# A change to a kernel

A Trainium2 kernel in raw Bass. Each change is traced through the code before it is run; then its result is given, and at the end why.

## The inputs

From the reference program:

~~~python
D_MODEL = 1024
BATCH = 1
SEQ = 1024
DEPTH = 1
HEAD_DIM = 64
NSA_HEADS = 8
NSA_KV = 2
SWA_HEADS = 8
SWA_KV = 2
SWA_WINDOW = 128
NSA_CMP_LEN = 32
NSA_CMP_STRIDE = 16
NSA_CMP_HIDDEN = 4 * HEAD_DIM
NSA_SEL_LEN = 64
NSA_TOP_N = 16
NSA_WINDOW = 512
BLOCK_Q = 128
SEL_Q_BLOCK = 64
D_FF = 4 * D_MODEL
LN_EPS = 1e-5
NEG_INF = -1e30
FORCE_SCORE = 1e9
NSA_Q = NSA_HEADS * HEAD_DIM
NSA_KVW = NSA_KV * HEAD_DIM
SWA_Q = SWA_HEADS * HEAD_DIM
SWA_KVW = SWA_KV * HEAD_DIM
IN_SIZES = (NSA_Q, NSA_KVW, NSA_KVW, NSA_KVW, NSA_KVW, NSA_KVW, NSA_KVW, 3 * NSA_HEADS, SWA_Q, SWA_KVW, SWA_KVW, D_MODEL, D_MODEL)
IN_COLS = sum(IN_SIZES)
kernel_name = "nsa_swa_sink_hybrid_deepnorm"
_drawn_inputs = setup_inputs
def setup_inputs(seed: int = 0) -> dict:
    key = jax.random.key(seed)
    ks = jax.random.split(key, 18)
    beta = (8.0 * DEPTH) ** -0.25
    def nrm(k, shape, scale):
        return jax.random.normal(k, shape, jnp.float32) * scale
    return {
        "x": nrm(ks[0], (BATCH, SEQ, D_MODEL), 1.0),
        "w_in": nrm(ks[1], (DEPTH, D_MODEL, IN_COLS), D_MODEL ** -0.5),
        "cmp_pos_k": nrm(ks[2], (DEPTH, NSA_CMP_LEN, HEAD_DIM), 0.02),
        "cmp_w1_k": nrm(ks[3], (DEPTH, NSA_CMP_LEN, HEAD_DIM, NSA_CMP_HIDDEN), (NSA_CMP_LEN * HEAD_DIM) ** -0.5),
        "cmp_w2_k": nrm(ks[4], (DEPTH, NSA_CMP_HIDDEN, HEAD_DIM), NSA_CMP_HIDDEN ** -0.5),
        "cmp_pos_v": nrm(ks[5], (DEPTH, NSA_CMP_LEN, HEAD_DIM), 0.02),
        "cmp_w1_v": nrm(ks[6], (DEPTH, NSA_CMP_LEN, HEAD_DIM, NSA_CMP_HIDDEN), (NSA_CMP_LEN * HEAD_DIM) ** -0.5),
        "cmp_w2_v": nrm(ks[7], (DEPTH, NSA_CMP_HIDDEN, HEAD_DIM), NSA_CMP_HIDDEN ** -0.5),
        "sink_logits": nrm(ks[8], (DEPTH, SWA_HEADS), 0.5),
        "w_branch_a": nrm(ks[9], (DEPTH, NSA_Q, D_MODEL), beta * NSA_Q ** -0.5),
        "w_branch_b": nrm(ks[10], (DEPTH, SWA_Q, D_MODEL), beta * SWA_Q ** -0.5),
        "w_out": nrm(ks[11], (DEPTH, D_MODEL, D_MODEL), beta * D_MODEL ** -0.5),
        "ln1_g": 1.0 + nrm(ks[12], (DEPTH, D_MODEL), 0.02),
        "ln1_b": nrm(ks[13], (DEPTH, D_MODEL), 0.02),
        "w_up": nrm(ks[14], (DEPTH, D_MODEL, D_FF), D_MODEL ** -0.5),
        "w_down": nrm(ks[15], (DEPTH, D_FF, D_MODEL), beta * D_FF ** -0.5),
        "ln2_g": 1.0 + nrm(ks[16], (DEPTH, D_MODEL), 0.02),
        "ln2_b": nrm(ks[17], (DEPTH, D_MODEL), 0.02),
    }
def setup_inputs(seed=0):
    import zlib
    import numpy as np
    out = dict(_drawn_inputs(seed))
    spreads = {}
    factors = {'cmp_pos_k': 8.0,
     'cmp_w1_k': 8.0,
     'cmp_w2_k': 7.933,
     'cmp_pos_v': 8.0,
     'cmp_w1_v': 3.642,
     'sink_logits': 8.0,
     'ln1_g': 2.774,
     'ln2_g': 8.172,
     'ln2_b': 8.219,
     'ln1_b': 6.667}
    for name, (base, spread) in spreads.items():
        noise = np.random.default_rng([zlib.crc32(name.encode()), seed]).standard_normal(out[name].shape)
        drawn = base * np.exp(spread * noise) if base else spread * noise
        out[name] = __import__('jax').numpy.asarray(drawn.astype(out[name].dtype))
    for name, factor in factors.items():
        out[name] = (out[name] * factor).astype(out[name].dtype)
    return out
~~~

## The kernel

This version passes the check below. Parts that the changes do not touch are left out, as marked.

~~~python
from contextlib import ExitStack
import numpy as np
import concourse.bass as bass
from concourse import mybir
F32 = mybir.dt.float32
F32R = mybir.dt.float32r
ALU = mybir.AluOpType
ACT = mybir.ActivationFunctionType
P = 128
SEQ = 1024
D_MODEL = 1024
HEAD_DIM = 64
HEADS = 8
KV = 2
R = HEADS // KV
CMP_LEN = 32
CMP_STRIDE = 16
CMP_HIDDEN = 4 * HEAD_DIM
SWA_WINDOW = 128
NSA_WINDOW = 512
D_FF = 4 * D_MODEL
LN_EPS = 1e-5
MASKED = 2.0 ** 100
ALPHA = 2.0 ** 0.25
QB = SEQ // P
KT = D_MODEL // P
HALF = 512
CB = 64
CT = CMP_LEN * HEAD_DIM // P
BRANCHES = 3
CHUNK = 2
CHUNKS = D_FF // (CHUNK * P)
KVW = KV * HEAD_DIM
COL_QA = 0
COL_KC = HEADS * HEAD_DIM
COL_VC = COL_KC + KVW
COL_KS = COL_VC + KVW
COL_VS = COL_KS + KVW
COL_KW = COL_VS + KVW
COL_VW = COL_KW + KVW
COL_GA = COL_VW + KVW
COL_QB = COL_GA + BRANCHES * HEADS
COL_KB = COL_QB + HEADS * HEAD_DIM
COL_VB = COL_KB + KVW
COL_GATE_A = COL_VB + KVW
COL_GATE_B = COL_GATE_A + D_MODEL
SLOPES = [2.0 ** (-8.0 * (i + 1) / (2 * HEADS)) for i in range(2 * HEADS)]
PT_RING = 4
LEAD = 2
GELU_IN = (2.0 / np.pi) ** 0.5
def at_least(engine, sem, count):
    if not (isinstance(count, int) and count <= 0):
        engine.wait_ge(sem, count)
def attention_units():
    units, step, part, seg, block = [], 0, 0, 0, 0
    for kind, g, qb in ([("swa", g, qb) for g in range(KV) for qb in range(QB)]
                        + [(kind, g, qb) for g in range(KV) for qb in range(QB) for kind in ("slc", "wc")]):
# ... lines 58 to 80 left out
        for segs in u["parts"]:
# ... lines 82 to 88 left out
        step += u["last_of_step"]
        units.append(u)
    return units, step, seg, block
def attention_order(units):
    order = [("part", units[0], i) for i in range(len(units[0]["parts"]))]
    for u, after in zip(units, units[1:] + [None]):
        parts = after["parts"] if after else []
        items = [((i + 0.5) / len(u["blocks"]), 1, "block", u, i) for i in range(len(u["blocks"]))]
        items += [((i - LEAD) / max(1, len(parts) - LEAD), 0, "part", after, i) for i in range(len(parts))]
        order += [x[2:] for x in sorted(items, key=lambda x: x[:2])]
    return [(place, *item) for place, item in enumerate(order)]
def in_turn(order, lags):
    work = []
    for place, kind, u, i in order:
        work += [(place + lag, n, what, u, i) for n, (what, (of, lag)) in enumerate(lags.items()) if of == kind]
        if kind == "part" and i == 0 and u["first_of_step"] and "stage" in lags:
            work.append((place + lags["stage"][1], -1, "stage", u, 0))
        if kind == "block" and i == len(u["blocks"]) - 1 and u["last_of_step"] and "outputs" in lags:
            work.append((place + lags["outputs"][1], -1, "outputs", u, 0))
    return [x[2:] for x in sorted(work, key=lambda x: x[:2])]
def layer(nc, x, w_in, pos_k, w1_k, w2_k, pos_v, w1_v, w2_v, sinks, w_branch_a, w_branch_b, w_out,
          ln1_g, ln1_b, w_up, w_down, ln2_g, ln2_b, out):
    ctx = ExitStack()
    kb_ = 1024
    base = 16512
    def sb(name, at, shape, dt=F32):
        return nc.alloc_sbuf_tensor_at(name, shape, dt, offset=base + int(at * kb_))
    def sem(name):
        return ctx.enter_context(nc.semaphore(name))
    ident = sb("ident", 0, [P, P])
    sink_row = sb("sink_row", 0.5625, [P, HEADS])
    sink_neg = sb("sink_neg", 0.59375, [P, HEADS])
# ... lines 121 to 128 left out
    qb_ = sb("qb", 18, [P, 4, SEQ])
# ... lines 130 to 140 left out
    t_cmp = sb("t_cmp", 66, [P, QB, CB])
    p_slc = sb("p_slc", 68, [P, R, SEQ])
    p_wc = sb("p_wc", 84, [P, R, NSA_WINDOW + 2 * P])
    p_swa = [sb(f"p_swa{i}", 84 + 4 * i, [P, R, 2 * P]) for i in range(2)]
    pt_hi = [sb(f"pt_hi{i}", 96 + 4 * i, [P, R, P], F32R) for i in range(PT_RING)]
    pt_lo = [sb(f"pt_lo{i}", 98 + 4 * i, [P, R, P], F32R) for i in range(PT_RING)]
    q_st = [sb(f"q_st{i}", 112 + 2 * i, [P, R, P], F32R) for i in range(2)]
    o_sum = sb("o_sum", 116, [P, R, P])
    m_neg = sb("m_neg", 118, [P, 2, 8])
    row_l = sb("row_l", 118.25, [P, 2, 8])
    row_s = sb("row_s", 118.375, [P, 2, 8])
    sink_e = sb("sink_e", 118.5, [P, 2, 8])
    wo_hi = sb("wo_hi", 58, [P, KT, D_MODEL], F32R)
    wo_lo = sb("wo_lo", 90, [P, KT, D_MODEL], F32R)
    hh = sb("hh", 58, [P, KT, SEQ], F32R)
# ... lines 156 to 162 left out
    for i, what in enumerate(("slc", "win", "swa")):
# ... lines 164 to 191 left out
    k_hi["cmp"] = sb("k_hi_cmp", 202, [P, KV, CB], F32R)
    k_lo["cmp"] = sb("k_lo_cmp", 202.5, [P, KV, CB], F32R)
    v_hl["cmp"] = sb("v_hl_cmp", 203, [P, 1, KV, 2 * HEAD_DIM], F32R)
    gate = sb("gate", 204, [P, QB, BRANCHES * HEADS])
    wb_lo = sb("wb_lo", 202, [P, KT, P], F32R)
    ps = ctx.enter_context(nc.psum_tensor("ps", [P, 8, HALF], F32))
    def wide(bank):
        return ps[:, bank:bank + 2, :].rearrange("p a b -> p (a b)")
    def score_row(part):
        b = score_bank[part]
        return ps[:, b:min(b + 2, SCORE_BANKS), :].rearrange("p a b -> p (a b)")
    def tiles(bank):
        return ps[:, bank:bank + 2, :].rearrange("p a (b c) -> p (a b) c", c=P)
    TURN, OUT_BANK = (4, 5, 6), 7
    HIDDEN_BANK, SMALL_BANK = 6, 7
    Y_A, Y_B = 4, 6
# ... lines 208 to 242 left out
    consts_done = sem("consts_done")
    q_hi_ready = sem("q_hi_ready")
    q_lo_ready = sem("q_lo_ready")
    scores_done = sem("scores_done")
    row_max = sem("row_max")
    exp_done = sem("exp_done")
    sink_exp = sem("sink_exp")
    scale_step = sem("scale_step")
    scale_ready = sem("scale_ready")
    probs_ready = sem("probs_ready")
    probs_turned = sem("probs_turned")
    pt_hi_ready = sem("pt_hi_ready")
    pt_lo_ready = sem("pt_lo_ready")
    values_done = sem("values_done")
    o_low_ready = sem("o_low_ready")
    o_ready = sem("o_ready")
# ... lines 259 to 293 left out
    units, STEPS, SEGS, BLOCKS = attention_units()
# ... lines 295 to 298 left out
        before = [last_unit_of[b] for b in shares if b in last_unit_of]
        u["buffer_free"] = max((b["block0"] + len(b["blocks"]) for b in before), default=0)
        last_unit_of[u["buffer"]] = u
    parts_of = [sum(len(u["parts"]) for u in units if u["step"] <= step) for step in range(STEPS)]
    q_free = [0, 0] + parts_of[:STEPS - 2]
    SCORE_BANKS = 4
    score_bank, scores_free, holds, at_bank = [], [], [0] * SCORE_BANKS, 0
    for u in units:
        for p in u["parts"]:
            banks = -(-max(s["score0"] + s["keys"] for s in p) // HALF)
            at_bank += at_bank % banks
            score_bank.append(at_bank % SCORE_BANKS)
            scores_free.append(max(holds[score_bank[-1]:score_bank[-1] + banks]))
            holds[score_bank[-1]:score_bank[-1] + banks] = [p[-1]["number"] + 1] * banks
            at_bank += banks
    order = attention_order(units)
    def probs(u):
        return {"swa": p_swa[u["step"] % 2], "slc": p_slc, "wc": p_wc}[u["kind"]]
    def slope(u, s):
        return float(SLOPES[(0 if u["kind"] == "swa" else HEADS) + R * u["g"] + s["r"]])
    def query_scale(u, r):
        return float(np.float32(-HEAD_DIM ** -0.5 / slope(u, {"r": r})))
    def table(u, s):
        if s["what"] == "cmp":
            return t_cmp[:, u["qb"], :]
        t = {"slc": t_slc, "win": t_win, "swa": t_swa}[s["what"]]
        return t[:, s["table0"]:s["table0"] + s["keys"]]
    def heads_out(u):
        return qb_ if u["kind"] == "swa" else qa
    N_BEFORE_MERGE = 17
    W_COLS = {0: COL_KC, 1: COL_VC, 10: COL_KS, 11: COL_VS, 12: COL_KW, 13: COL_VW, 14: COL_KB, 15: COL_VB,
              16: COL_GA}
    GATE_USE = (9, 8)
    UP_USE = (GATE_USE[0] + KT, GATE_USE[1] + KT)
    ROW_OUT = KT // 2
    def columns(w, col):
        return w[0, :, bass.ds(col, P)].rearrange("(k p) c -> p k c", p=P)
    block = ctx.enter_context(nc.Block())
    @block.sync
    def _(sp):
        def load_x(n, slot, tile, loaded, used):
            at_least(sp, used[slot], n)
            sp.dma_start(x_raw[slot][:, :], x[0, bass.ds(tile * P, P), :]).then_inc(loaded[slot], 16)
        def load_w(slot, n, src):
            at_least(sp, w_lo_ready[slot], n)
            sp.dma_start(w_raw[slot][:, :, :], src).then_inc(w_loaded[slot], 16)
        def load_row(slot, n, src):
            at_least(sp, row_lo_ready[slot], n)
            sp.dma_start(row_raw[slot][:, :], src).then_inc(row_loaded[slot], 16)
# ... lines 348 to 356 left out
        for kind, w1 in enumerate((w1_k, w1_v)):
# ... lines 358 to 376 left out
        def load_branches(j):
            for half, w in enumerate((w_branch_a, w_branch_b)):
                sp.dma_start(wb_raw[:, 4 * half:4 * half + 4, :], columns(w, j * P)).then_inc(wb_loaded, 16)
# ... lines 380 to 422 left out
    def _(pool):
# ... lines 424 to 429 left out
        for kind in range(2):
# ... lines 431 to 439 left out
        for kind in range(2):
            for g in range(KV):
                seq = kcs[2 * kind + g][:, :].rearrange("p (c t two) -> p two t c", t=CT // 2, two=2)
                for late in range(2):
                    rows = slice(late * CT // 2, (late + 1) * CT // 2)
                    pos = posT[:, kind * CT + late * CT // 2:kind * CT + (late + 1) * CT // 2]
                    pool.tensor_tensor(cx[kind][:, rows, g, 0:CB - 1], seq[:, 0, :, late:late + CB - 1],
                                       pos.unsqueeze(2).to_broadcast([P, CT // 2, CB - 1]),
                                       ALU.add).then_inc(cx_ready, 1)
        pool.wait_ge(product_done[0], GATE_USE[0])
        pool.iota(t_swa[:, :], [[-1, 2 * P]], base=P, channel_multiplier=1,
# ... lines 451 to 464 left out
        for t, width in ((t_swa, 2 * P), (t_win, NSA_WINDOW + P)):
            pool.affine_select(out=t[:, :], in_=t[:, :], pattern=[[1, width]], compare_op=ALU.is_gt,
                               fill=MASKED, base=0, channel_multiplier=-1).then_inc(masks_ready, 1)
        for u in units:
            p = probs(u)
            for part, segs in enumerate(u["parts"]):
                pool.wait_ge(scale_ready, u["part0"] + part + 1)
                for s in segs:
                    row = p[:, s["r"], s["at"]:s["at"] + s["keys"]]
                    pool.tensor_scalar(row, row, row_s[:, u["number"] % 2, s["column"]:s["column"] + 1], 1.0,
                                       ALU.mult, ALU.mult).then_inc(probs_ready, 1)
        for j in range(KT):
            pool.wait_ge(gated, j * 2 + 2)
            pool.tensor_tensor(merged[:, j, :], sg_a[:, :], sg_b[:, :], ALU.add).then_inc(merged_ready, 1)
        def norm_affine(t, count, done):
            pool.wait_ge(normed, count + 1)
            pool.tensor_tensor(acc[:, t, :], acc[:, t, :], ln_g[:, :], ALU.mult).then_inc(ln_scaled, 1)
            pool.wait_ge(ln_scaled, count + 1)
            pool.tensor_tensor(acc[:, t, :], acc[:, t, :], ln_b[:, :], ALU.add).then_inc(ln_done, 1)
        pool.wait_ge(ln_in, 32)
        for t in range(QB):
            norm_affine(t, t, ln_done)
        for t in range(QB):
            pool.wait_ge(h_turned, t + 1)
            pool.tensor_scalar(acc[:, t, :], acc[:, t, :], ALPHA, 1.0, ALU.mult, ALU.mult).then_inc(residual_ready, 1)
        with pool.Fori(0, CHUNKS) as c:
            for slot in range(CHUNK):
                pool.wait_ge(relu_ready[slot], c + 1)
                pool.wait_ge(ul_ready[slot], c + 1)
                pool.tensor_tensor(usq[slot][:, :], relu[slot][:, :], relu[slot][:, :],
                                   ALU.mult).then_inc(usq_ready[slot], 1)
        pool.wait_ge(ln_in, 64)
        for t in range(QB):
            norm_affine(t, t + QB, ln_done)
    @block.scalar
    def _(act):
        def split_x(n, slot, tile):
            act.wait_ge(x_turned[slot], n + 1)
            act.activation(xh[:, :, bass.ds(tile * P, P)], tiles(4 + 2 * slot), ACT.Copy).then_inc(xh_ready[slot], 1)
        def split_w(slot, n):
            act.wait_ge(w_loaded[slot], (n + 1) * 16)
            at_least(act, product_done[slot], n)
            act.activation(w_hi[slot][:, :, :], w_raw[slot][:, :, :], ACT.Copy).then_inc(w_hi_ready[slot], 1)
# ... lines 508 to 516 left out
        for g in range(KV):
            rows = slice(g * HEAD_DIM, (g + 1) * HEAD_DIM)
            act.activation(kcs[g][0:HEAD_DIM, :], wide(0)[rows, :], ACT.Copy).then_inc(kc_ready, 1)
            act.activation(kcs[g][HEAD_DIM:P, 0:SEQ - 1], wide(0)[rows, 1:SEQ],
                           ACT.Copy).then_inc(kc_ready if g == 0 else product_taken[0], 1)
        with act.Fori(0, 4) as j:
            split_w(1, j + 1)
# ... lines 524 to 530 left out
        def keys_high(what, slot, n):
            act.wait_ge(product_done[slot], n + 1)
            for g in range(KV):
                rows = slice(g * HEAD_DIM, (g + 1) * HEAD_DIM)
                for to in range(2):
                    act.activation(k_hi[what][to * HEAD_DIM:(to + 1) * HEAD_DIM, g, :], wide(2 * slot)[rows, :],
                                   ACT.Copy).then_inc(kv_hi_ready, 1)
        def values_high(what, i):
            act.wait_ge(v_turned, i + 1)
            for g in range(KV):
                act.activation(v_hl[what][:, :, g, 0:HEAD_DIM], tiles(4)[:, :, g * HEAD_DIM:(g + 1) * HEAD_DIM],
                               ACT.Copy).then_inc(v_hi_ready, 1)
        def values_out(dst, slot, n):
            act.wait_ge(product_done[slot], n + 1)
            act.activation(dst[:, :], wide(2 * slot), ACT.Copy).then_inc(product_taken[slot], 1)
# ... lines 546 to 567 left out
        act.wait_ge(v_turned, 4)
        act.activation(gate[:, :, :], tiles(4)[:, :, 0:BRANCHES * HEADS], ACT.Sigmoid).then_inc(gate_ready, 1)
        def stage_queries(u):
            step = u["step"]
            at_least(act, scores_done, q_free[step])
            for r in range(R):
                rows = slice((r % 2) * HEAD_DIM, (r % 2 + 1) * HEAD_DIM)
                act.activation(q_st[step % 2][rows, r, :],
                               heads_out(u)[rows, 2 * u["g"] + r // 2, u["qb"] * P:(u["qb"] + 1) * P],
                               ACT.Copy, scale=query_scale(u, r)).then_inc(q_hi_ready, 1)
        def exps(u, part):
            p = probs(u)
            for s in u["parts"][part]:
                n = u["number"] % 2
                c = s["column"]
                act.wait_ge(row_max, s["number"] + 1)
                row = p[:, s["r"], s["at"]:s["at"] + s["keys"]]
                act.activation(row, row, ACT.Exp, scale=-1.0, bias=m_neg[:, n, c:c + 1],
                               accum_out=row_l[:, n, c:c + 1]).then_inc(exp_done, 1)
            if u["kind"] == "swa":
                for s in u["parts"][part]:
                    n, c = u["number"] % 2, s["column"]
                    h = R * u["g"] + s["r"]
                    act.activation(sink_e[:, n, c:c + 1], sink_row[:, h:h + 1], ACT.Exp,
                                   bias=m_neg[:, n, c:c + 1]).then_inc(sink_exp, 1)
        def turned_high(u, i):
            t = u["block0"] + i
            rows = CB if u["blocks"][i][0] == "cmp" else P
            act.wait_ge(probs_turned, t + 1)
            at_least(act, values_done, t - PT_RING + 1)
            act.activation(pt_hi[t % PT_RING][0:rows, :, :], ps[0:rows, TURN[t % 3], :].rearrange("p (r q) -> p r q", r=R),
                           ACT.Copy).then_inc(pt_hi_ready, 1)
        def outputs_low(u):
            act.wait_ge(values_done, u["block0"] + len(u["blocks"]))
            at_least(act, o_ready, 2 * u["step"])
            act.activation(o_sum[0:HEAD_DIM, :, :],
                           ps[HEAD_DIM:P, OUT_BANK, :].rearrange("p (r q) -> p r q", r=R),
                           ACT.Copy).then_inc(o_low_ready, 1)
        act.wait_ge(product_done[0], GATE_USE[0])
        act.wait_ge(sinks_in, 16)
        for what, u, i in in_turn(order, {"exp": ("part", 0.6), "high": ("block", 0.5), "stage": ("step", -3.2),
                                          "outputs": ("step", 2.3)}):
            if what == "stage":
                stage_queries(u)
            elif what == "exp":
                exps(u, i)
# ... lines 614 to 626 left out
        def merge(j):
            split_w(1, j + GATE_USE[1])
            act.wait_ge(wb_loaded, j * 32 + 32)
            at_least(act, y_done[1], j)
            act.activation(wb_hi[:, :, :], wb_raw[:, :, :], ACT.Copy).then_inc(wb_hi_ready, 1)
            for slot, sg, use in ((0, sg_a, j + GATE_USE[0]), (1, sg_b, j + GATE_USE[1])):
                act.wait_ge(product_done[slot], use + 1)
                at_least(act, merged_ready, j)
                act.activation(sg[:, :], wide(2 * slot), ACT.Sigmoid).then_inc(sg_ready[slot], 1)
                if slot == 0:
                    split_w(0, j + (GATE_USE[0] + 1))
# ... lines 638 to 640 left out
        def split_row(slot, n, hi):
            act.wait_ge(row_loaded[slot], (n + 1) * 16)
            act.activation(hi, row_raw[slot][:, :], ACT.Copy).then_inc(row_hi_ready[slot], 1)
        def stage_merged(slot, n, tile):
            at_least(act, mix_done[slot], n)
            act.activation(mst_hi[slot][:, :, :], merged[:, :, bass.ds(tile * P, P)],
                           ACT.Copy).then_inc(mst_hi_ready[slot], 1)
        def deviation(slot, count):
            act.wait_ge(var_ready, count + 1)
            act.activation(rstd[:, slot, 0:1], mv[:, slot, 1:2], ACT.Sqrt, bias=eps[:, :]).then_inc(std_ready, 1)
        act.wait_ge(merged_ready, KT)
        act.wait_ge(y_done[1], KT)
# ... lines 653 to 667 left out
        def relu_out(slot, c):
            act.wait_ge(product_done[slot], c + (UP_USE[slot] + 1))
            at_least(act, usq_ready[slot], c)
            act.activation(relu[slot][:, :], wide(2 * slot), ACT.Relu).then_inc(relu_ready[slot], 1)
        def hidden_high(slot, c, parity):
            act.wait_ge(usq_ready[slot], c + 1)
            at_least(act, down_done, (c - 1) * 16)
            act.activation(uh[parity][:, slot, :], usq[slot][:, :], ACT.Copy).then_inc(uh_ready[slot], 1)
        def down_weights(c):
            for slot in range(CHUNK):
                act.wait_ge(row_loaded[slot], (c + (ROW_OUT + 1)) * 16)
                at_least(act, down_done, c * 16)
                act.activation(wd_hi[slot][:, :], row_raw[slot][:, :], ACT.Copy).then_inc(row_hi_ready[slot], 1)
        def mlp_step(c, parity, ups, splits):
            down_weights(c)
            if ups:
                for slot in range(CHUNK):
                    if splits:
                        split_w(slot, c + (UP_USE[slot] + 2))
                    relu_out(slot, c + 1)
                for slot in range(CHUNK):
                    hidden_high(slot, c + 1, 1 - parity)
# ... lines 690 to 704 left out
    def _(dve):
        def split_x(n, slot, tile):
            dve.wait_ge(xh_ready[slot], n + 1)
            cols = bass.ds(tile * P, P)
            dve.tensor_tensor(xl[:, :, cols], tiles(4 + 2 * slot), xh[:, :, cols],
                              ALU.subtract).then_inc(xl_ready[slot], 1)
        def split_w(slot, n):
            dve.wait_ge(w_hi_ready[slot], n + 1)
            dve.tensor_tensor(w_lo[slot][:, :, :], w_raw[slot][:, :, :], w_hi[slot][:, :, :],
                              ALU.subtract).then_inc(w_lo_ready[slot], 1)
# ... lines 715 to 746 left out
        def keys_low(what, slot, number):
            dve.wait_ge(kv_hi_ready, 4 * number + 4)
            for g in range(KV):
                rows = slice(g * HEAD_DIM, (g + 1) * HEAD_DIM)
                for to in range(2):
                    last = dve.tensor_tensor(k_lo[what][to * HEAD_DIM:(to + 1) * HEAD_DIM, g, :], wide(2 * slot)[rows, :],
                                             k_hi[what][rows, g, :], ALU.subtract)
                    last.then_inc(product_taken[slot] if g and to else kv_lo_ready, 1)
        def values_low(what, number):
            dve.wait_ge(v_hi_ready, 2 * number + 2)
            for g in range(KV):
                dve.tensor_tensor(v_hl[what][:, :, g, HEAD_DIM:P], tiles(4)[:, :, g * HEAD_DIM:(g + 1) * HEAD_DIM],
                                  v_hl[what][:, :, g, 0:HEAD_DIM], ALU.subtract).then_inc(v_lo_ready, 1)
# ... lines 760 to 763 left out
        dve.tensor_tensor(k_lo["cmp"][:, :, :], ps[:, SMALL_BANK, 0:P].rearrange("p (g c) -> p g c", g=KV),
                          k_hi["cmp"][:, :, :], ALU.subtract).then_inc(cmp_lo_ready, 1)
        dve.tensor_tensor(v_hl["cmp"][0:CB, 0, :, HEAD_DIM:P],
                          ps[0:CB, SMALL_BANK, P:2 * P].rearrange("p (g d) -> p g d", g=KV),
                          v_hl["cmp"][0:CB, 0, :, 0:HEAD_DIM], ALU.subtract).then_inc(cmp_lo_ready, 1)
        split_w(1, 6)
        keys_low("win", 0, 1)
# ... lines 771 to 778 left out
        dve.wait_ge(sinks_in, 16)
        dve.tensor_scalar(sink_neg[:, :], sink_row[:, :], -1.0, None, ALU.mult).then_inc(consts_done, 1)
        dve.wait_ge(gate_ready, 1)
        cmp_gates = gate[:, 0, :].rearrange("p (h b) -> p h b", b=BRANCHES)[:, :, 0]
        dve.tensor_scalar(cmp_gates, cmp_gates, seen[:, :], None, ALU.mult).then_inc(consts_done, 1)
        dve.wait_ge(consts_done, 2)
        def stage_queries(u):
            step = u["step"]
            for r in range(R):
                rows = slice((r % 2) * HEAD_DIM, (r % 2 + 1) * HEAD_DIM)
                other = slice((1 - r % 2) * HEAD_DIM, (2 - r % 2) * HEAD_DIM)
                dve.wait_ge(q_hi_ready, R * step + r + 1)
                dve.scalar_tensor_tensor(
                    out=q_st[step % 2][other, r, :],
                    in0=heads_out(u)[rows, 2 * u["g"] + r // 2, u["qb"] * P:(u["qb"] + 1) * P],
                    scalar=query_scale(u, r), in1=q_st[step % 2][rows, r, :],
                    op0=ALU.mult, op1=ALU.subtract).then_inc(q_lo_ready, 1)
        def maxima(u, part):
            p = probs(u)
            at_least(dve, probs_turned, u["buffer_free"])
            dve.wait_ge(scores_done, u["part0"] + part + 1)
            row = score_row(u["part0"] + part)
            for s in u["parts"][part]:
                c, h = s["column"], R * u["g"] + s["r"]
                start = sink_neg[:, h:h + 1] if u["kind"] == "swa" else 3e38
                dve.tensor_tensor_reduce(out=p[:, s["r"], s["at"]:s["at"] + s["keys"]],
                                         in0=row[:, s["score0"]:s["score0"] + s["keys"]],
                                         in1=table(u, s), scale=slope(u, s), scalar=start, op0=ALU.add, op1=ALU.min,
                                         accum_out=m_neg[:, u["number"] % 2, c:c + 1]).then_inc(row_max, 1)
        def scales(u, part):
            n = u["number"] % 2
            segs = u["parts"][part]
            first, count = segs[0]["column"], len(segs)
            dve.wait_ge(exp_done, segs[-1]["number"] + 1)
            total = row_l[:, n, first:first + count]
            scale = row_s[:, n, first:first + count]
            if u["kind"] == "swa":
                dve.wait_ge(sink_exp, u["part0"] + part + 1)
                dve.tensor_tensor(total, total, sink_e[:, n, first:first + count], ALU.add).then_inc(scale_step, 1)
                dve.wait_ge(scale_step, u["part0"] + part + 1)
                dve.reciprocal(scale, total).then_inc(scale_ready, 1)
            else:
                dve.reciprocal(scale, total).then_inc(scale_step, 1)
                dve.wait_ge(scale_step, u["part0"] + part + 1)
                col = BRANCHES * (R * u["g"] + segs[0]["r"])
                gates = gate[:, u["qb"], col + 1:col + 2] if u["kind"] == "slc" else gate[:, u["qb"], col:col + 3:2]
                dve.tensor_tensor(scale, scale, gates, ALU.mult).then_inc(scale_ready, 1)
        def turned_low(u, i):
            t = u["block0"] + i
            rows = CB if u["blocks"][i][0] == "cmp" else P
            dve.wait_ge(pt_hi_ready, t + 1)
            dve.tensor_tensor(pt_lo[t % PT_RING][0:rows, :, :], ps[0:rows, TURN[t % 3], :].rearrange("p (r q) -> p r q", r=R),
                              pt_hi[t % PT_RING][0:rows, :, :], ALU.subtract).then_inc(pt_lo_ready, 1)
        def outputs(u):
            dve.wait_ge(o_low_ready, u["step"] + 1)
            both = ps[0:HEAD_DIM, OUT_BANK, :].rearrange("p (a b q) -> p b a q", b=2, q=P)
            low = o_sum[0:HEAD_DIM, :, :].rearrange("p (a b) q -> p b a q", b=2)
            for odd in range(2):
                dve.tensor_tensor(heads_out(u)[odd * HEAD_DIM:(odd + 1) * HEAD_DIM, 2 * u["g"]:2 * u["g"] + 2,
                                               u["qb"] * P:(u["qb"] + 1) * P],
                                  both[:, odd], low[:, odd], ALU.add).then_inc(o_ready, 1)
        dve.wait_ge(masks_ready, 10)
        for what, u, i in in_turn(order, {"maxima": ("part", 0.2), "scales": ("part", 2.2), "low": ("block", 1.5),
                                          "stage": ("step", -3.1), "outputs": ("step", 2.4)}):
            if what == "stage":
                stage_queries(u)
            elif what == "maxima":
                maxima(u, i)
            elif what == "scales":
                scales(u, i)
            elif what == "low":
                turned_low(u, i)
            else:
# ... lines 852 to 861 left out
        with dve.Fori(0, KT) as j:
# ... lines 863 to 866 left out
            for slot, sg, bank in ((0, sg_a, Y_A), (1, sg_b, Y_B)):
                dve.wait_ge(sg_ready[slot], j + 1)
                dve.wait_ge(y_done[slot], j + 1)
                dve.tensor_tensor(sg[:, :], sg[:, :], wide(bank), ALU.mult).then_inc(gated, 1)
        def split_row(slot, n, lo, hi):
            dve.wait_ge(row_hi_ready[slot], n + 1)
            dve.tensor_tensor(lo, row_raw[slot][:, :], hi, ALU.subtract).then_inc(row_lo_ready[slot], 1)
        def stage_merged(slot, n, tile):
            dve.wait_ge(mst_hi_ready[slot], n + 1)
            dve.tensor_tensor(mst_lo[slot][:, :, :], merged[:, :, bass.ds(tile * P, P)], mst_hi[slot][:, :, :],
                              ALU.subtract).then_inc(mst_lo_ready[slot], 1)
        STEPS_OF_NORM = 3
        def norm(t, slot, count):
            for half in range(2):
                dve.bn_stats(bn[:, slot, half, :], acc[:, t, half * HALF:(half + 1) * HALF]).then_inc(ln_step, 1)
            dve.wait_ge(ln_step, count * STEPS_OF_NORM + 2)
            dve.bn_aggr(mv[:, slot, :], bn[:, slot, :, :].rearrange("p a b -> p (a b)")).then_inc(var_ready, 1)
            dve.wait_ge(std_ready, count + 1)
            dve.reciprocal(rstd[:, slot, 1:2], rstd[:, slot, 0:1]).then_inc(ln_step, 1)
            dve.wait_ge(ln_step, count * STEPS_OF_NORM + 3)
            dve.tensor_scalar(acc[:, t, :], acc[:, t, :], mv[:, slot, 0:1], rstd[:, slot, 1:2],
                              ALU.subtract, ALU.mult).then_inc(normed, 1)
        def add_residual(slot, n, t):
            dve.wait_ge(xres_in[slot], (n + 1) * 16)
            dve.wait_ge(mix_done[slot], n + 1)
            dve.scalar_tensor_tensor(out=acc[:, t, :], in0=x_raw[slot][:, :], scalar=ALPHA, in1=wide(2 * slot),
                                     op0=ALU.mult, op1=ALU.add).then_inc(z_ready[slot], 1)
            dve.wait_ge(z_ready[slot], n + 1)
        stage_merged(0, 0, 0)
# ... lines 896 to 911 left out
        def hidden_low(slot, c, parity):
            dve.wait_ge(uh_ready[slot], c + 1)
            dve.tensor_tensor(ul[parity][:, slot, :], usq[slot][:, :], uh[parity][:, slot, :],
                              ALU.subtract).then_inc(ul_ready[slot], 1)
        def add_down(c, q):
            dve.wait_ge(down_done, c * 16 + (q + 1))
            cols = acc[:, q // 2, (q % 2) * HALF:(q % 2 + 1) * HALF]
            dve.tensor_tensor(cols, cols, ps[:, 4 + q % 4, :], ALU.add).then_inc(down_added, 1)
        def mlp_step(c, parity, ups, splits):
            for slot in range(CHUNK):
                split_row(slot, c + ROW_OUT, wd_lo[slot][:, :], wd_hi[slot][:, :])
            if splits:
                for slot in range(CHUNK):
                    split_w(slot, c + (UP_USE[slot] + 2))
            if ups:
                hidden_low(0, c + 1, 1 - parity)
            for q in range(16):
                if ups and q == 3:
                    hidden_low(1, c + 1, 1 - parity)
                add_down(c, q)
# ... lines 932 to 947 left out
    def _(pe):
        def turn_x(n, slot):
            pe.wait_ge(x_in[slot], (n + 1) * 16)
            at_least(pe, xl_ready[slot], n)
            for k in range(KT):
                last = pe.transpose(tiles(4 + 2 * slot)[:, k, :], x_raw[slot][:, k * P:(k + 1) * P], ident[:, :])
            last.then_inc(x_turned[slot], 1)
        def product(slot, n, hi, lo, taken):
            pe.wait_ge(w_lo_ready[slot], n + 1)
            at_least(pe, product_taken[slot], taken)
            for k in range(KT):
                for p, (w, a) in enumerate(((w_hi, hi), (w_hi, lo), (w_lo, hi))):
                    for half in range(2):
                        last = pe.matmul(ps[:, 2 * slot + half, :], w[slot][:, k, :],
                                         a[:, k, half * HALF:(half + 1) * HALF],
                                         start=(k == 0 and p == 0), stop=(k == KT - 1 and p == 2))
            last.then_inc(product_done[slot], 1)
# ... lines 965 to 983 left out
        for kind in range(2):
# ... lines 985 to 1000 left out
        last.then_inc(cmp_done, 1)
        def turn_values(src, number, slot, n):
            pe.wait_ge(product_taken[slot], n + 1)
            at_least(pe, v_lo_ready, 2 * number)
            for k in range(QB):
                last = pe.transpose(tiles(4)[:, k, :], src[:, k * P:(k + 1) * P], ident[:, :])
            last.then_inc(v_turned, 1)
# ... lines 1008 to 1016 left out
        turn_values(gaT, 3, 0, 8)
        def in_banks(start, count):
            edges = [start] + [e for e in (HALF, 2 * HALF) if start < e < start + count] + [start + count]
            return [(a - start, b - a) for a, b in zip(edges, edges[1:])]
        def scores(u, part):
            number = u["part0"] + part
            row = score_row(number)
            pe.wait_ge(q_lo_ready, R * (u["step"] + 1))
            at_least(pe, row_max, scores_free[number])
            for s in u["parts"][part]:
                for c, n in in_banks(s["score0"], s["keys"]):
                    for k in (k_hi, k_lo):
                        last = pe.matmul(row[:, s["score0"] + c:s["score0"] + c + n],
                                         q_st[u["step"] % 2][:, s["r"], :],
                                         k[s["what"]][:, u["g"], s["key0"] + c:s["key0"] + c + n],
                                         start=(k is k_hi), stop=(k is k_lo))
            last.then_inc(scores_done, 1)
        def turn_probs(u, i):
            t = u["block0"] + i
            what, _, at = u["blocks"][i]
            rows = CB if what == "cmp" else P
            pe.wait_ge(probs_ready, u["seg0"] + len(u["segs"]))
            at_least(pe, pt_lo_ready, t - 2)
            for r in range(R):
                last = pe.transpose(ps[0:rows, TURN[t % 3], r * P:(r + 1) * P], probs(u)[:, r, at:at + rows],
                                    ident[:, :])
            last.then_inc(probs_turned, 1)
        def weigh_values(u, i):
            t = u["block0"] + i
# ... lines 1046 to 1060 left out
        pe.wait_ge(gate_ready, 1)
        pe.wait_ge(product_taken[0], GATE_USE[0])
        pe.wait_ge(product_taken[1], GATE_USE[1])
        for what, u, i in in_turn(order, {"scores": ("part", 0), "turn": ("block", 0), "weigh": ("block", 2.1)}):
            if what == "scores":
                scores(u, i)
            elif what == "turn":
# ... lines 1068 to 1071 left out
        pe.wait_ge(pt_lo_ready, BLOCKS)
        pe.wait_ge(row_max, SEGS)
        for slot in range(2):
            turn_x(QB // 2, slot)
# ... lines 1076 to 1099 left out
        def mix(n, slot):
            pe.wait_ge(mst_lo_ready[slot], n + 1)
            at_least(pe, z_ready[slot], n)
            for k in range(KT):
                for p, (a, w) in enumerate(((mst_hi, wo_hi), (mst_hi, wo_lo), (mst_lo, wo_hi))):
                    for half in range(2):
                        last = pe.matmul(ps[:, 2 * slot + half, :], a[slot][:, k, :],
                                         w[:, k, half * HALF:(half + 1) * HALF],
                                         start=(k == 0 and p == 0), stop=(k == KT - 1 and p == 2))
            last.then_inc(mix_done[slot], 1)
# ... lines 1110 to 1123 left out
        def up(c):
            for slot in range(CHUNK):
                at_least(pe, relu_ready[slot], c)
                product(slot, c + UP_USE[slot], hh, hl, 0)
# ... lines 1128 to 1160 left out
_INS = ["x", "w_in", "cmp_pos_k", "cmp_w1_k", "cmp_w2_k", "cmp_pos_v", "cmp_w1_v", "cmp_w2_v", "sink_logits",
        "w_branch_a", "w_branch_b", "w_out", "ln1_g", "ln1_b", "w_up", "w_down", "ln2_g", "ln2_b"]
def kernel(**inputs):
    import concourse.bacc as bacc
    from concourse.bass_utils import run_bass_kernel_spmd
    nc = bacc.Bacc("TRN2", target_bir_lowering=False, num_devices=1)
    arrays = {f"in_{name}": np.ascontiguousarray(inputs[name]) for name in _INS}
    args = [nc.dram_tensor(name, a.shape, mybir.dt.from_np(a.dtype), kind="ExternalInput").ap()
            for name, a in arrays.items()]
    args.append(nc.dram_tensor("out_h", (1, SEQ, D_MODEL), F32, kind="ExternalOutput").ap())
    layer(nc, *args)
    return run_bass_kernel_spmd(nc, [arrays], core_ids=[0]).results[0]["out_h"]
~~~

## The check

Each version is built for the chip and then run in the instruction-level simulator with its race detector on. The run must end, and the outputs must be finite and agree with the reference within bounds. A version can fail by a data race, a semaphore race, a deadlock, NaN or inf, wrong values, a read of memory that it has not written, or a refusal by the build. The simulator fills memory that was never written with NaN and refuses most reads of bytes that still belong to an earlier tile. The race detector takes semaphore waits and drains, with what follows from them, as order. Queue order serves between TensorE's matmuls and transposes, except in the row-tile case below; on another engine it does not order a compute instruction's write after an earlier compute instruction's read, whatever the distance. It also counts as data races, when nothing orders them, two engines on one PSUM bank and 32-partition quadrant, reads included; two matmuls from different row tiles of one tiling mode into one bank and quadrant; and two Pool instructions in which different Q7 cores both read or both write the same 16 partitions, the cores being counted from each operand's start partition. A wait on an engine's compute instruction covers its earlier compute instructions. Most reads of SBUF or PSUM bytes last written under another tensor's name are refused, padding included.

## Change 1, to the kernel above

~~~diff
--- before.py
+++ after.py
@@ -46,7 +46,7 @@
 COL_GATE_B = COL_GATE_A + D_MODEL
 SLOPES = [2.0 ** (-8.0 * (i + 1) / (2 * HEADS)) for i in range(2 * HEADS)]
 PT_RING = 4
-LEAD = 2
+HANDOVER = 0.15
 GELU_IN = (2.0 / np.pi) ** 0.5
 def at_least(engine, sem, count):
     if not (isinstance(count, int) and count <= 0):
@@ -89,23 +89,55 @@
         step += u["last_of_step"]
         units.append(u)
     return units, step, seg, block
-def attention_order(units):
-    order = [("part", units[0], i) for i in range(len(units[0]["parts"]))]
-    for u, after in zip(units, units[1:] + [None]):
-        parts = after["parts"] if after else []
-        items = [((i + 0.5) / len(u["blocks"]), 1, "block", u, i) for i in range(len(u["blocks"]))]
-        items += [((i - LEAD) / max(1, len(parts) - LEAD), 0, "part", after, i) for i in range(len(parts))]
-        order += [x[2:] for x in sorted(items, key=lambda x: x[:2])]
-    return [(place, *item) for place, item in enumerate(order)]
-def in_turn(order, lags):
-    work = []
-    for place, kind, u, i in order:
-        work += [(place + lag, n, what, u, i) for n, (what, (of, lag)) in enumerate(lags.items()) if of == kind]
-        if kind == "part" and i == 0 and u["first_of_step"] and "stage" in lags:
-            work.append((place + lags["stage"][1], -1, "stage", u, 0))
-        if kind == "block" and i == len(u["blocks"]) - 1 and u["last_of_step"] and "outputs" in lags:
-            work.append((place + lags["outputs"][1], -1, "outputs", u, 0))
-    return [x[2:] for x in sorted(work, key=lambda x: x[:2])]
+def attention_orders(units, q_free, score_free, block_free):
+    def cost(kind, u, i):
+        if kind in ("scores", "maxima", "exp", "scale"):
+            keys = [s["keys"] for s in u["parts"][i]]
+            return {"scores": sum(2 * max(0.11, n / 2400) for n in keys), "maxima": sum(0.07 + n / 960 for n in keys),
+                    "exp": sum(0.31 + n / 1200 for n in keys), "scale": sum(0.25 + n / 1200 for n in keys)}[kind]
+        return {"stage_high": 0.85, "stage_low": 0.85, "sinks": 0.1, "sums": 0.08, "turn": 0.43, "high": 0.5,
+                "low": 0.62, "weigh": 0.43, "out_low": 0.5, "out": 0.7}[kind]
+    engines = {"pe": ("weigh", "turn", "scores"), "act": ("out_low", "high", "exp", "stage_high"),
+               "dve": ("out", "low", "sums", "stage_low", "maxima"), "pool": ("scale", "sinks")}
+    steps = [u for u in units if u["first_of_step"]]
+    parts = [(u, i) for u in units for i in range(len(u["parts"]))]
+    blocks = [(u, i) for u in units for i in range(len(u["blocks"]))]
+    swa = [u for u in units if u["kind"] == "swa"]
+    last_block = [u["block0"] + len(u["blocks"]) for u in units if u["last_of_step"]]
+    work = {"stage_high": [(u, 0) for u in steps], "stage_low": [(u, 0) for u in steps],
+            "out_low": [(u, 0) for u in steps], "out": [(u, 0) for u in steps], "sinks": [(u, 0) for u in swa],
+            **{k: parts for k in ("scores", "maxima", "exp", "sums", "scale")},
+            **{k: blocks for k in ("turn", "high", "low", "weigh")}}
+    ends = {kind: [] for kind in work}
+    def needs(kind, u, i, n):
+        return {"stage_high": {"scores": q_free[min(n, len(q_free) - 1)]}, "stage_low": {"stage_high": n + 1},
+                "scores": {"stage_low": u["step"] + 1, "maxima": score_free[min(n, len(score_free) - 1)]},
+                "maxima": {"scores": n + 1, "turn": block_free[u["number"]]},
+                "sinks": {"turn": block_free[u["number"]]},
+                "exp": {"maxima": n + 1, "sinks": u["step"] + 1 if u["kind"] == "swa" else 0},
+                "sums": {"exp": n + 1}, "scale": {"sums": n + 1},
+                "turn": {"scale": u["part0"] + len(u["parts"]), "low": n - 2}, "high": {"turn": n + 1, "weigh": n + 1 - PT_RING},
+                "low": {"high": n + 1}, "weigh": {"low": n + 1, "out": u["step"]},
+                "out_low": {"weigh": last_block[u["step"]]}, "out": {"out_low": n + 1}}[kind]
+    free = dict.fromkeys(engines, 0.0)
+    orders = {engine: [] for engine in engines}
+    while any(len(ends[kind]) < len(work[kind]) for kind in work):
+        ready = []
+        for engine, kinds in engines.items():
+            for rank, kind in enumerate(kinds):
+                n = len(ends[kind])
+                if n == len(work[kind]):
+                    continue
+                need = needs(kind, *work[kind][n], n)
+                if all(len(ends[k]) >= count for k, count in need.items()):
+                    start = max([free[engine]] + [ends[k][count - 1] + HANDOVER for k, count in need.items() if count > 0])
+                    ready.append((start, rank, engine, kind, n))
+        start, _, engine, kind, n = min(ready)
+        u, i = work[kind][n]
+        free[engine] = start + cost(kind, u, i)
+        ends[kind].append(free[engine])
+        orders[engine].append((kind, u, i))
+    return orders
 def layer(nc, x, w_in, pos_k, w1_k, w2_k, pos_v, w1_v, w2_v, sinks, w_branch_a, w_branch_b, w_out,
           ln1_g, ln1_b, w_up, w_down, ln2_g, ln2_b, out):
     ctx = ExitStack()
@@ -141,7 +173,7 @@
     t_cmp = sb("t_cmp", 66, [P, QB, CB])
     p_slc = sb("p_slc", 68, [P, R, SEQ])
     p_wc = sb("p_wc", 84, [P, R, NSA_WINDOW + 2 * P])
-    p_swa = [sb(f"p_swa{i}", 84 + 4 * i, [P, R, 2 * P]) for i in range(2)]
+    p_swa = [sb(f"p_swa{i}", 84 + 6 * i, [P, R, 2 * P + 1]) for i in range(2)]
     pt_hi = [sb(f"pt_hi{i}", 96 + 4 * i, [P, R, P], F32R) for i in range(PT_RING)]
     pt_lo = [sb(f"pt_lo{i}", 98 + 4 * i, [P, R, P], F32R) for i in range(PT_RING)]
     q_st = [sb(f"q_st{i}", 112 + 2 * i, [P, R, P], F32R) for i in range(2)]
@@ -149,7 +181,6 @@
     m_neg = sb("m_neg", 118, [P, 2, 8])
     row_l = sb("row_l", 118.25, [P, 2, 8])
     row_s = sb("row_s", 118.375, [P, 2, 8])
-    sink_e = sb("sink_e", 118.5, [P, 2, 8])
     wo_hi = sb("wo_hi", 58, [P, KT, D_MODEL], F32R)
     wo_lo = sb("wo_lo", 90, [P, KT, D_MODEL], F32R)
     hh = sb("hh", 58, [P, KT, SEQ], F32R)
@@ -246,8 +277,7 @@
     scores_done = sem("scores_done")
     row_max = sem("row_max")
     exp_done = sem("exp_done")
-    sink_exp = sem("sink_exp")
-    scale_step = sem("scale_step")
+    sinks_placed = sem("sinks_placed")
     scale_ready = sem("scale_ready")
     probs_ready = sem("probs_ready")
     probs_turned = sem("probs_turned")
@@ -302,16 +332,17 @@
     parts_of = [sum(len(u["parts"]) for u in units if u["step"] <= step) for step in range(STEPS)]
     q_free = [0, 0] + parts_of[:STEPS - 2]
     SCORE_BANKS = 4
-    score_bank, scores_free, holds, at_bank = [], [], [0] * SCORE_BANKS, 0
+    score_bank, scores_free, holds, at_bank = [], [], [(0, 0)] * SCORE_BANKS, 0
     for u in units:
         for p in u["parts"]:
             banks = -(-max(s["score0"] + s["keys"] for s in p) // HALF)
             at_bank += at_bank % banks
             score_bank.append(at_bank % SCORE_BANKS)
-            scores_free.append(max(holds[score_bank[-1]:score_bank[-1] + banks]))
-            holds[score_bank[-1]:score_bank[-1] + banks] = [p[-1]["number"] + 1] * banks
+            scores_free.append(max(holds[score_bank[-1]:score_bank[-1] + banks], key=lambda h: h[0]))
+            holds[score_bank[-1]:score_bank[-1] + banks] = [(len(scores_free), p[-1]["number"] + 1)] * banks
             at_bank += banks
-    order = attention_order(units)
+    orders = attention_orders(units, q_free, [parts for parts, _ in scores_free],
+                              [u["buffer_free"] for u in units])
     def probs(u):
         return {"swa": p_swa[u["step"] % 2], "slc": p_slc, "wc": p_wc}[u["kind"]]
     def slope(u, s):
@@ -465,14 +496,24 @@
         for t, width in ((t_swa, 2 * P), (t_win, NSA_WINDOW + P)):
             pool.affine_select(out=t[:, :], in_=t[:, :], pattern=[[1, width]], compare_op=ALU.is_gt,
                                fill=MASKED, base=0, channel_multiplier=-1).then_inc(masks_ready, 1)
-        for u in units:
-            p = probs(u)
-            for part, segs in enumerate(u["parts"]):
-                pool.wait_ge(scale_ready, u["part0"] + part + 1)
-                for s in segs:
-                    row = p[:, s["r"], s["at"]:s["at"] + s["keys"]]
-                    pool.tensor_scalar(row, row, row_s[:, u["number"] % 2, s["column"]:s["column"] + 1], 1.0,
-                                       ALU.mult, ALU.mult).then_inc(probs_ready, 1)
+        def place_sinks(u):
+            at_least(pool, probs_turned, u["buffer_free"])
+            keys = u["parts"][0][0]["keys"]
+            pool.tensor_copy(probs(u)[:, :, keys], sink_neg[:, R * u["g"]:R * (u["g"] + 1)]).then_inc(sinks_placed, 1)
+        def scale_probs(u, part):
+            pool.wait_ge(scale_ready, u["part0"] + part + 1)
+            for s in u["parts"][part]:
+                row = probs(u)[:, s["r"], s["at"]:s["at"] + s["keys"]]
+                gate_col = BRANCHES * (R * u["g"] + s["r"]) + {"cmp": 0, "slc": 1, "win": 2, "swa": 0}[s["what"]]
+                pool.tensor_scalar(row, row, row_s[:, u["number"] % 2, s["column"]:s["column"] + 1],
+                                   1.0 if u["kind"] == "swa" else gate[:, u["qb"], gate_col:gate_col + 1],
+                                   ALU.mult, ALU.mult).then_inc(probs_ready, 1)
+        pool.wait_ge(consts_done, 2)
+        for what, u, i in orders["pool"]:
+            if what == "sinks":
+                place_sinks(u)
+            else:
+                scale_probs(u, i)
         for j in range(KT):
             pool.wait_ge(gated, j * 2 + 2)
             pool.tensor_tensor(merged[:, j, :], sg_a[:, :], sg_b[:, :], ALU.add).then_inc(merged_ready, 1)
@@ -581,15 +622,11 @@
                 n = u["number"] % 2
                 c = s["column"]
                 act.wait_ge(row_max, s["number"] + 1)
-                row = p[:, s["r"], s["at"]:s["at"] + s["keys"]]
+                if u["kind"] == "swa":
+                    act.wait_ge(sinks_placed, u["step"] + 1)
+                row = p[:, s["r"], s["at"]:s["at"] + s["keys"] + (u["kind"] == "swa")]
                 act.activation(row, row, ACT.Exp, scale=-1.0, bias=m_neg[:, n, c:c + 1],
                                accum_out=row_l[:, n, c:c + 1]).then_inc(exp_done, 1)
-            if u["kind"] == "swa":
-                for s in u["parts"][part]:
-                    n, c = u["number"] % 2, s["column"]
-                    h = R * u["g"] + s["r"]
-                    act.activation(sink_e[:, n, c:c + 1], sink_row[:, h:h + 1], ACT.Exp,
-                                   bias=m_neg[:, n, c:c + 1]).then_inc(sink_exp, 1)
         def turned_high(u, i):
             t = u["block0"] + i
             rows = CB if u["blocks"][i][0] == "cmp" else P
@@ -605,9 +642,8 @@
                            ACT.Copy).then_inc(o_low_ready, 1)
         act.wait_ge(product_done[0], GATE_USE[0])
         act.wait_ge(sinks_in, 16)
-        for what, u, i in in_turn(order, {"exp": ("part", 0.6), "high": ("block", 0.5), "stage": ("step", -3.2),
-                                          "outputs": ("step", 2.3)}):
-            if what == "stage":
+        for what, u, i in orders["act"]:
+            if what == "stage_high":
                 stage_queries(u)
             elif what == "exp":
                 exps(u, i)
@@ -805,24 +841,11 @@
                                          in0=row[:, s["score0"]:s["score0"] + s["keys"]],
                                          in1=table(u, s), scale=slope(u, s), scalar=start, op0=ALU.add, op1=ALU.min,
                                          accum_out=m_neg[:, u["number"] % 2, c:c + 1]).then_inc(row_max, 1)
-        def scales(u, part):
-            n = u["number"] % 2
-            segs = u["parts"][part]
-            first, count = segs[0]["column"], len(segs)
+        def one_over_sums(u, part):
+            n, segs = u["number"] % 2, u["parts"][part]
             dve.wait_ge(exp_done, segs[-1]["number"] + 1)
-            total = row_l[:, n, first:first + count]
-            scale = row_s[:, n, first:first + count]
-            if u["kind"] == "swa":
-                dve.wait_ge(sink_exp, u["part0"] + part + 1)
-                dve.tensor_tensor(total, total, sink_e[:, n, first:first + count], ALU.add).then_inc(scale_step, 1)
-                dve.wait_ge(scale_step, u["part0"] + part + 1)
-                dve.reciprocal(scale, total).then_inc(scale_ready, 1)
-            else:
-                dve.reciprocal(scale, total).then_inc(scale_step, 1)
-                dve.wait_ge(scale_step, u["part0"] + part + 1)
-                col = BRANCHES * (R * u["g"] + segs[0]["r"])
-                gates = gate[:, u["qb"], col + 1:col + 2] if u["kind"] == "slc" else gate[:, u["qb"], col:col + 3:2]
-                dve.tensor_tensor(scale, scale, gates, ALU.mult).then_inc(scale_ready, 1)
+            cols = slice(segs[0]["column"], segs[-1]["column"] + 1)
+            dve.reciprocal(row_s[:, n, cols], row_l[:, n, cols]).then_inc(scale_ready, 1)
         def turned_low(u, i):
             t = u["block0"] + i
             rows = CB if u["blocks"][i][0] == "cmp" else P
@@ -838,14 +861,13 @@
                                                u["qb"] * P:(u["qb"] + 1) * P],
                                   both[:, odd], low[:, odd], ALU.add).then_inc(o_ready, 1)
         dve.wait_ge(masks_ready, 10)
-        for what, u, i in in_turn(order, {"maxima": ("part", 0.2), "scales": ("part", 2.2), "low": ("block", 1.5),
-                                          "stage": ("step", -3.1), "outputs": ("step", 2.4)}):
-            if what == "stage":
+        for what, u, i in orders["dve"]:
+            if what == "stage_low":
                 stage_queries(u)
             elif what == "maxima":
                 maxima(u, i)
-            elif what == "scales":
-                scales(u, i)
+            elif what == "sums":
+                one_over_sums(u, i)
             elif what == "low":
                 turned_low(u, i)
             else:
@@ -1022,7 +1044,7 @@
             number = u["part0"] + part
             row = score_row(number)
             pe.wait_ge(q_lo_ready, R * (u["step"] + 1))
-            at_least(pe, row_max, scores_free[number])
+            at_least(pe, row_max, scores_free[number][1])
             for s in u["parts"][part]:
                 for c, n in in_banks(s["score0"], s["keys"]):
                     for k in (k_hi, k_lo):
@@ -1061,7 +1083,7 @@
         pe.wait_ge(gate_ready, 1)
         pe.wait_ge(product_taken[0], GATE_USE[0])
         pe.wait_ge(product_taken[1], GATE_USE[1])
-        for what, u, i in in_turn(order, {"scores": ("part", 0), "turn": ("block", 0), "weigh": ("block", 2.1)}):
+        for what, u, i in orders["pe"]:
             if what == "scores":
                 scores(u, i)
             elif what == "turn":
~~~

### Trace

1. The diff in order.
- `LEAD` becomes `HANDOVER`. `attention_order`/`in_turn` become `attention_orders`, a cost model that emits one list per engine.
- `p_swa` goes to 84 and 90 KiB, with 257 columns per head. `sink_e`, `sink_exp` and `scale_step` go; `sinks_placed` comes.
- `holds` and `scores_free` now carry (parts, segments).
- Pool gains `place_sinks`, a gate factor in `scale_probs`, and `wait_ge(consts_done, 2)`.
- ACT's exp covers one more column for swa and drops the separate sink exps.
- DVE keeps only a reciprocal per part.
- PE waits on `scores_free[number][1]`, and its loop takes `orders["pe"]`.

2. Space. `p_swa[i]` takes 4 × 257 × 4 = 4112 bytes: 84 to 88.02 and 90 to 94.02 KiB. `p_slc` ends at 84 and `pt_hi[0]` starts at 96, so only `p_wc` (84 to 96) overlaps among the attention tiles. `p_wc` is guarded by `buffer_free`, the maximum over `before`. The lines filling `shares` are left out.

3. Could Pool's early write into 84–94 KiB hit prologue tiles still in use? Pool waits `consts_done` >= 2. DVE's second increment follows `gate_ready`, which follows `v_turned` >= 4. That covers DVE's queue, ACT's up to the gates, and PE's up to the last value transpose. Two DVE increments are printed, and DVE itself waits for 2. Pool has issued all its masks before this wait, while DVE waits `masks_ready` 10 only after `consts_done`, so no cycle forms.

4. Sink arithmetic. The placed value is -sink. Exp computes exp(-(-sink) + m_neg) = exp(sink - max), which is what the removed activation gave, and `accum_out` now includes it. The old wait `sink_exp >= part0+part+1`, with one increment per segment, fits one segment per swa part (one head). `probs(u)[:, :, keys]` is [128, 4], as is the slice of `sink_neg`. At qb 0 the column is 128 if that segment has 128 keys, and 256 for a full window; both lie below 257. `maxima` fills the columns before it, so exp reads nothing unwritten provided swa `at` is 0. That field's definition is in left-out `attention_units`.

5. Does the sink column race when a buffer is reused? Unit 0 and unit 2 both use `p_swa[0]`. Unit 0: Pool copies, ACT waits `sinks_placed` 1, exp, `exp_done`, DVE reciprocal, `scale_ready`, Pool scale, `probs_ready`, PE turn, `probs_turned`. Unit 2's copy on Pool and its `maxima` on DVE both wait `probs_turned` >= `buffer_free`. If unit 2's maxima overwrite column 128, the chain already covers unit 0's exp and copy. Within one unit, maxima and the copy touch different columns. Last swa unit, step 15: exp waits 16, and there are 16 copies.

6. Gates. Old slc used col+1; wc used col and col+2. The new map gives slc 1, cmp 0, win 2, all times 1/sum. The two pointer scalars are both fp32, so they share a dtype, as the Trainium skill's VectorE page asks where there are two. The operands are in SBUF, so Pool may reach them. `gate` was written by ACT and partly by DVE, both before `consts_done` 2.

7. Removed waits. `scale_step` ordered a DVE read after a DVE write; the remaining reciprocal reads `row_l` from ACT after `exp_done` and writes `row_s` straight for Pool. No same-engine read-after-write remains there.

8. Can the lists deadlock? Each kind's model needs are compared with the printed waits. turn: `low: n-2` is `pt_lo_ready` t-2. high: weigh n-3 is `values_done` t-3. stage_high: `q_free` in parts. scores: maxima parts, translated to segments by the same tuple, since `len(scores_free)` after the append is part number + 1. out_low also waits `o_ready` 2·step, which the model implies through weigh needing out >= step. sinks: `block_free`. exp: step+1 sinks. The emission is therefore a feasible order of all engines. weigh's own waits are left out. `needs` evaluates every entry for every kind; indices n are clamped by `min`, and the others use the unit.

9. Do small arrays indexed by `number % 2` race under the new order? For units sharing a buffer, `probs_turned` orders them. The open case is the first slc, unit 16 after unit 14: `p_slc` has no earlier user, so `buffer_free` is 0, yet `m_neg[:, 0, c]` is read by exp(14, c). The order can come from DVE having issued sums(14, c), which waits `exp_done`, before maxima(16, c).
   In the model, maxima(15, 0) needs the last turn of unit 13, at least 0.15+0.08+0.15+0.46+0.15+0.43+0.15 = 1.57 µs after exp(13, 3) ends. With unit 14's maxima ready, ACT meanwhile runs unit 14's exps at 0.52 each, besides two highs. Maxima of unit 15 add 1.35, and scores(16) also needs stage_low(16), 0.85 on DVE. Lows of unit 13 and an out come ahead by rank. sums outranks maxima when both are ready, so sums(14, c) should precede maxima(16, c). The margin is narrowest at c = 3: exps 14 end near 3.1 to 3.6 against maxima(16, 3) near 3.5 even without the 0.85 and the lows. With those it is later. The full schedule is not run here, so this closes as likely.

10. `row_l` and `row_s` at the same spot. exp(16, c) follows `row_max` from maxima(16, c), thus after sums(14, c) if step 9 holds. sums(16, 0) writes `row_s[0, 0]`, read by Pool's scale(14, 0). DVE's low(14, 0) carries that order through `pt_hi_ready`. low(14, 0) becomes ready near 5.4; exp(16, 0) cannot end before exps 15, near 5.7 plus at least 0.4. Ordered. Unit 17 (wc) waits for unit 15 through the shared buffer; unit 18 waits for unit 16's turn.

11. PSUM. Turn banks are rewritten only after `pt_lo_ready` t-2, the low of t-3, which follows its high. Score banks wait on `row_max` of every earlier holder. The output bank's first weigh is in left-out lines. Different interleaving changes none of these counts.

12. Branch names: `stage_high`, `stage_low`, `sums`, `low` and `turn` match printed tests; ACT's test for `high` is left out but the old key was the same.

13. Forecast. No certain fault appears. The riskiest new access is Pool's write of the sink column, closed by `at_least(pool, probs_turned, u["buffer_free"])` and `act.wait_ge(sinks_placed, u["step"] + 1)`. The residual risk is a data race on `m_neg` at unit 16, resting on model order. The forecast is a pass.

Verdict before the run: it passes the check (chance of passing: 77 in 100).

### Result

The version failed with a data race.

~~~text
PsumBankConflict: PSUM bank conflict (core 0): Activation READ(ps) and the earlier PE WRITE(ps) both use PSUM bank 7, partitions 64-95, and nothing orders them: the earlier instruction is PE instruction #1359 and engine Activation is only synchronized with PE instructions through #1357.
Prior Instruction I-6757 :  PE Matmult out=[dt.float32@ps_set+3584:[[4096, 128], [1, 512]]] in=[dt.float32r@pt_lo3_89_set:[[512, 128], [1, 512]], dt.float32r@v_hl_win_115_set:[[2048, 128], [1, 128]]] start_tensor_calc=False stop_tensor_calc=False tile_size=(128, 128) tile_position=(0, 0)  update:S[values_done]++1
Current Instruction I-1724 : ACT Activation wait:S[o_ready]>=32 out=[dt.float32@o_sum_92_set:[[512, 64], [1, 512]]] in=[dt.float32@ps_set+265728:[[4096, 64], [1, 512]], 0, 1, 0] func=ActivationFunctionType.Copy  update:S[o_low_ready]++1
~~~

## Trying a fix

The earlier access is a PE matmul, #1359, which writes bank 7 from `v_hl_win` and increments `values_done`. The current one is ACT's copy out of bank 7 into `o_sum`; its `o_ready>=32` is 2 × step 16, the first step with two units, slc 16 and wc 17. ACT is ordered only through #1357. `outputs_low(u)` waits for `values_done` at `u["block0"] + len(u["blocks"])`. The removed `in_turn` passed the unit with `last_of_step`, wc. The change lists `out_low` over `steps`, the units with `first_of_step`, so the wait ends at the slc blocks. The model's `last_block[u["step"]]` placed the copy late but gives no wait. The copy needs the last unit of each step, as the model counts. `out` has the same slip, harmless because `outputs` uses fields common to both units; mend both lists.

~~~diff
--- before.py
+++ after.py
@@ -106,5 +106,6 @@
     last_block = [u["block0"] + len(u["blocks"]) for u in units if u["last_of_step"]]
     work = {"stage_high": [(u, 0) for u in steps], "stage_low": [(u, 0) for u in steps],
-            "out_low": [(u, 0) for u in steps], "out": [(u, 0) for u in steps], "sinks": [(u, 0) for u in swa],
+            "out_low": [(u, 0) for u in units if u["last_of_step"]],
+            "out": [(u, 0) for u in units if u["last_of_step"]], "sinks": [(u, 0) for u in swa],
             **{k: parts for k in ("scores", "maxima", "exp", "sums", "scale")},
             **{k: blocks for k in ("turn", "high", "low", "weigh")}}
~~~

`outputs_low` now waits for the last wc block, so its read of bank 7 follows every matmul of the step. Swa steps have one unit and keep their counts. The model's needs and costs for `out_low` and `out` depend only on the step, so all four orders stay the same and no deadlock is added. The remaining risk is a fault after step 16, likely at a buffer reuse or in the hand-over to the merge, which rests partly on left-out lines. Chance of passing: 88 in 100.

The patched version passed the check.

The run confirms that the missing order was the wc unit's. It does not test the `out` entry alone, which changes no emitted instruction; the patched version was not run on a chip. The patch cures the fault: `outputs_low` now waits for the blocks it reads. It gives up no rightful overlap and keeps the four orders. Handing `outputs_low` the step's last block count would do as well.

## Why change 1 failed

A semaphore wait orders only what its count covers, and a later place in ACT's list does not by itself add a wait on PE. The printed `outputs_low(u)` takes its count from `u`; before the change, `u` was always the step's last unit.

The fault is real on a chip. The Trainium skill's PSUM page says such an overlap raises `PSUM_COLLISION` and mostly returns wrong data. Even without one, the copied sum could be partial.

The trace in hindsight. Step 8 went wrong. It says each kind's model needs are "compared with the printed waits", but for out_low it compares only `o_ready`. The `values_done` wait was never set beside `last_block[u["step"]]`, although the diff prints the new lists and the removed `u["last_of_step"]` test.

Step 11 covers the first weigh into the output bank but not the copy out of it, and closes with "Different interleaving changes none of these counts". That holds for the counts it names, but the unit handed to `outputs_low` had changed, and its count with it. Step 1 listed the new order function without the unit each kind receives, and step 12 compared names only. Step 13's "No certain fault appears" was false as well, and it put the residual risk on `m_neg` instead of bank 7.

Step 9's possible `m_neg` race is in lines the patched version keeps, and that version passed. Its microsecond estimates stay unconfirmed, because the full schedule was not run by hand.

To carry over. When a scheduler is rewritten, check for each kind of work which unit is handed to the emitting function, and compute the semaphore count that function derives from it. A correct place in the model's order does not supply the wait.
